# A change to a kernel

A Trainium2 kernel in Tile. Each change is traced through the code before it is run; then its result is given, and at the end why.

## The inputs

From the reference program:

~~~python
D_MODEL = 1024
BATCH = 1
SEQ = 512
DEPTH = 2
GRID_W = 64
CTX_LEN = 256
HEAD_DIM = 64
ATTN_DIM = D_MODEL // 2
N_Q_HEADS = ATTN_DIM // HEAD_DIM
N_KV_HEADS = N_Q_HEADS // 4
Q_PER_KV = N_Q_HEADS // N_KV_HEADS
KV_DIM = N_KV_HEADS * HEAD_DIM
GMLP_DIM = D_MODEL - ATTN_DIM
GMLP_GROUP_DIM = 128
N_GMLP_GROUPS = GMLP_DIM // GMLP_GROUP_DIM
CHUNK = 128
MIX_DIM = ATTN_DIM + GMLP_DIM
IN_DIM = ATTN_DIM + 2 * KV_DIM + 2 * GMLP_DIM
FF_DIM = 4 * D_MODEL
Q_BLOCK = 128
ROPE_THETA = 10000.0
EPS = 1e-6
N_MOD = 6
kernel_name = "hybrid_gmlp_gqa_prefix_dit"
_drawn_inputs = setup_inputs
def setup_inputs(seed: int = 0) -> dict:
    key = jax.random.key(seed)
    ks = jax.random.split(key, 17)
    f32 = jnp.float32
    nrm = lambda k, shape, s: (jax.random.normal(k, shape, f32) * s)
    gain = lambda k, shape: 1.0 + 0.02 * jax.random.normal(k, shape, f32)
    return {
        "x": nrm(ks[0], (BATCH, SEQ, D_MODEL), 1.0),
        "c": nrm(ks[1], (BATCH, D_MODEL), 1.0),
        "ctx": nrm(ks[2], (BATCH, CTX_LEN, D_MODEL), 1.0),
        "c_ctx": nrm(ks[3], (D_MODEL,), 1.0),
        "w_mod": nrm(ks[4], (DEPTH, D_MODEL, N_MOD * D_MODEL), D_MODEL ** -0.5),
        "b_mod": nrm(ks[5], (DEPTH, N_MOD * D_MODEL), 0.02),
        "norm1_g": gain(ks[6], (DEPTH, D_MODEL)),
        "w_in": nrm(ks[7], (DEPTH, D_MODEL, IN_DIM), D_MODEL ** -0.5),
        "q_norm_g": gain(ks[8], (DEPTH, HEAD_DIM)),
        "k_norm_g": gain(ks[9], (DEPTH, HEAD_DIM)),
        "gmlp_norm_g": gain(ks[10], (DEPTH, GMLP_DIM)),
        "w_spatial": nrm(ks[11], (DEPTH, N_GMLP_GROUPS, CHUNK, CHUNK), CHUNK ** -0.5),
        "b_spatial": gain(ks[12], (DEPTH, N_GMLP_GROUPS, CHUNK)),
        "w_out": nrm(ks[13], (DEPTH, MIX_DIM, D_MODEL), MIX_DIM ** -0.5),
        "norm2_g": gain(ks[14], (DEPTH, D_MODEL)),
        "w_ff1": nrm(ks[15], (DEPTH, D_MODEL, FF_DIM), D_MODEL ** -0.5),
        "w_ff2": nrm(ks[16], (DEPTH, FF_DIM, D_MODEL), FF_DIM ** -0.5),
    }
def setup_inputs(seed=0):
    import zlib
    import numpy as np
    out = dict(_drawn_inputs(seed))
    spreads = {}
    factors = {'ctx': 3.367,
     'norm1_g': 4.145,
     'q_norm_g': 8.0,
     'k_norm_g': 8.0,
     'gmlp_norm_g': 7.095,
     'b_spatial': 7.271,
     'norm2_g': 2.863}
    for name, (base, spread) in spreads.items():
        noise = np.random.default_rng([zlib.crc32(name.encode()), seed]).standard_normal(out[name].shape)
        drawn = base * np.exp(spread * noise) if base else spread * noise
        out[name] = __import__('jax').numpy.asarray(drawn.astype(out[name].dtype))
    for name, factor in factors.items():
        out[name] = (out[name] * factor).astype(out[name].dtype)
    return out
~~~

## The kernel

This version passes the check below. Lines that stand in the diff are not repeated here, as marked.

~~~python
from contextlib import ExitStack
import numpy as np
import concourse.bass as bass
import concourse.tile as tile
from concourse import mybir
from concourse._compat import with_exitstack
F32 = mybir.dt.float32
F32R = mybir.dt.float32r
I32 = mybir.dt.int32
AF = mybir.ActivationFunctionType
ALU = mybir.AluOpType
AX = mybir.AxisListType
D = 1024
KT = 8
SEQ = 512
CTX = 256
T = SEQ + CTX
DEPTH = 2
HD = 64
EPS = 1e-6
GELU_A = 0.044715
# ... lines 22 to 31 stand in the diff
    tmp = ctx.enter_context(tc.tile_pool(name="tmp", bufs=1))
    psum = ctx.enter_context(tc.tile_pool(name="psum", bufs=1, space=bass.MemoryType.PSUM))
    seq = [0]
    def nm(s):
        seq[0] += 1
        return f"{s}_{seq[0]}"
    def unit(tag, shape, dt=F32R):
        return units.tile(shape, dt, tag=tag, name=nm(tag))
    def tw(shape, dt=F32):
        return tmp.tile(shape, dt, tag="w", name=nm("w"), bufs=3)
    def tsm(shape, dt=F32):
# ... lines 43 to 64 stand in the diff
        yi = small(n, I32)
        vec.tensor_scalar(yi, sh, -1.0, 1597463007.0, op0=ALU.mult, op1=ALU.add)
        y = yi.bitcast(F32)
        t = small(n)
        for _ in range(3):
            vec.tensor_tensor(out=t, in0=y, in1=y, op=ALU.mult)
            vec.scalar_tensor_tensor(out=t, in0=t, scalar=-0.5, in1=v, op0=ALU.mult, op1=ALU.mult)
            vec.scalar_tensor_tensor(out=y, in0=t, scalar=1.5, in1=y, op0=ALU.add, op1=ALU.mult)
        return y
    c1 = const.tile([128, 280], F32, name="c1")
    nc.sync.dma_start(c1, pk1)
    P1 = lambda k: c1[:, PK1[k][0]:PK1[k][1]]
# ... lines 77 to 89 stand in the diff
    S4 = const.tile([128, 8, 4], F32R, name="S4")
    for i in range(2):
        act.copy(S4[:, :, i], sc[:, i, :])
# ... lines 93 to 153 stand in the diff
                ts = slice((tp * 2 + t) * 128, (tp * 2 + t + 1) * 128)
# ... lines 155 to 183 stand in the diff
            vec.tensor_scalar_mul(g, g, s)
            for hf in range(2):
# ... lines 186 to 202 stand in the diff
        Q = [unit(f"B{3 + i}", [128, 2, T]) for i in range(4)]
        def qk(ps4, tp, nh, which):
            sq = tsm([128, 2, nh, 64])
# ... lines 206 to 213 stand in the diff
                vec.tensor_tensor(out=t1, in0=ps4, in1=bcast(G[:, which, 0, tp * 2:tp * 2 + 2, :]), op=ALU.mult)
                t2 = tsm([128, 2, nh, 64])
                for hf in range(2):
                    o, i = slice(hf * 32, hf * 32 + 32), slice(32 - hf * 32, 64 - hf * 32)
                    vec.tensor_tensor(out=t2[:, :, :, o], in0=ps4[:, :, :, i], in1=bcast(G[:, which, 1, tp * 2:tp * 2 + 2, o]), op=ALU.mult)
                vec.tensor_tensor(out=t1, in0=t1, in1=t2, op=ALU.add)
# ... lines 220 to 225 stand in the diff
            vec.tensor_tensor(out=stk[:, :, :, 64:128], in0=t1, in1=stk[:, :, :, 0:64].bitcast(F32), op=ALU.subtract)
# ... lines 227 to 266 stand in the diff
            if dst is None:
                dst = t
# ... lines 269 to 288 stand in the diff
                    vec.bn_stats(out=st[:, i, :], in_=v[:, i * 128:i * 128 + 128])
                    vec.bn_aggr(out=mv[:, i, :], in_=st[:, i, :])
                ve = small(4)
                vec.tensor_scalar(ve, mv[:, :, 1], 4 * EPS, None, op0=ALU.add)
                r = rsqrt(ve, 4)
                for i in range(4):
# ... lines 295 to 422 stand in the diff
    A = lambda a: np.asarray(a)
    C = np.ascontiguousarray
    f = np.float32
    L = DEPTH
    o = {}
    xt = np.concatenate([A(x)[0].T, A(ctx)[0].T], axis=1)
    o["xT"] = C(xt.reshape(4, 2, 128, T).transpose(0, 2, 1, 3))
    col = lambda v: A(v).reshape(-1, 128).T
    ng = np.stack([A(norm1_g), A(norm2_g)], 1)
    o["pk1"] = C(np.concatenate([col(A(c)[0]), col(c_ctx), col(b_mod), col(ng), col(gmlp_norm_g), np.eye(128, dtype=f)], axis=1))
    perm = np.arange(64).reshape(2, 2, 16).transpose(1, 0, 2).reshape(64)
    rows = lambda a: np.broadcast_to(a[:, None, :], (L, 128, a.shape[-1]))
    o["pk2"] = C(np.concatenate([rows(A(q_norm_g)[:, perm]), rows(A(k_norm_g)[:, perm]), rows(A(b_spatial).reshape(L, 512))], axis=2))
    r = np.repeat(np.arange(SEQ // 64, dtype=f), 64)
    cl = np.tile(np.arange(64, dtype=f), SEQ // 64)
    inv = (10000.0 ** (-np.arange(16, dtype=f) / 16)).astype(f)
    ang = np.stack([r[:, None] * inv, cl[:, None] * inv], axis=1).astype(f).reshape(4, 128, 32)
    o["rope"] = C(np.stack([np.cos(ang), np.sin(ang)]).astype(f).transpose(2, 0, 1, 3))
    o["wsT"] = C(A(w_spatial).transpose(0, 3, 1, 2).reshape(L, 128, 512))
    o["w_mod"] = C(A(w_mod).reshape(L, 4, 2, 128, 12, 512).transpose(0, 4, 1, 3, 2, 5).reshape(L, 12, 4, 128, 1024))
    w = A(w_in)
    wq = w[:, :, 0:512].reshape(L, D, 8, 64)[..., perm].reshape(L, D, 512)
    wk = w[:, :, 512:640].reshape(L, D, 2, 64)[..., perm].reshape(L, D, 128)
    wt = np.concatenate([wk, w[:, :, 640:768], wq, w[:, :, 1280:1792]], axis=2)
    o["w_tok"] = C(wt.reshape(L, 2, 4, 128, 5, 256).transpose(0, 4, 1, 3, 2, 5).reshape(L, 5, 2, 128, 1024))
    o["w_u"] = C(w[:, :, 768:1280].reshape(L, 8, 128, 4, 128).transpose(0, 3, 2, 1, 4).reshape(L, 4, 128, 1024))
    wo = A(w_out).reshape(L, 2, 4, 128, 4, 256).transpose(0, 1, 4, 3, 2, 5).reshape(L, 2, 4, 128, 1024)
    o["w_out"] = C(wo[:, ::-1])
    o["w_ff1"] = C(A(w_ff1).reshape(L, 8, 128, 32, 128).transpose(0, 3, 2, 1, 4).reshape(L, 32, 128, 1024))
    o["w_ff2"] = C(A(w_ff2).reshape(L, 8, 4, 128, 4, 256).transpose(0, 1, 4, 3, 2, 5).reshape(L, 8, 4, 128, 1024))
    return o
def kernel(**inputs):
    import concourse.bacc as _bacc
    from concourse.bass_utils import run_bass_kernel_spmd as _run
    nc = _bacc.Bacc("TRN2", target_bir_lowering=False, num_devices=1)
    lay = _layout(**inputs)
    arrays, args = {}, []
    for name in _ORDER:
        a = lay[name]
        arrays[f"in_{name}"] = a
        args.append(nc.dram_tensor(f"in_{name}", a.shape, mybir.dt.from_np(a.dtype), kind="ExternalInput").ap())
    out = nc.dram_tensor("out_T", (8, 128, SEQ), F32, kind="ExternalOutput").ap()
    with tile.TileContext(nc) as tc:
        trunk(tc, *args, out)
    r = _run(nc, [arrays], core_ids=[0])
    o = np.asarray(r.results[0]["out_T"]).reshape(D, SEQ)
    return np.ascontiguousarray(o.T)[None]
~~~

## The check

Each version is built for the chip and then run in the instruction-level simulator with its race detector on. The run must end, and the outputs must be finite and agree with the reference within bounds. A version can fail by a data race, a semaphore race, a deadlock, NaN or inf, wrong values, a read of memory that it has not written, or a refusal by the build. The simulator fills memory that was never written with NaN and refuses most reads of bytes that still belong to an earlier tile. Tile gives a tile its slot at its first write; tiles of one tag take their slots in the order in which the code first writes them, while other ready work may be reordered; a deadlock over slots is found when the kernel is built.

## Change 1, to the kernel above

~~~diff
--- before.py
+++ after.py
@@ -22,10 +22,75 @@
 GELU_S = GELU_A * float(np.sqrt(2.0 / np.pi))
 PK1 = {"c": (0, 8), "cc": (8, 16), "bmod": (16, 112), "ng": (112, 144), "gn": (144, 152), "ident": (152, 280)}
 PK2 = {"qg": (0, 64), "kg": (64, 128), "bs": (128, 640)}
+class Flow:
+    def __init__(self):
+        self.vt = 0.0
+        self.todo = []
+        self.n = 0
+        self.fillers = []
+        self.busy = False
+    def defer(self, delay, fn):
+        self.n += 1
+        self.todo.append((self.vt + delay, self.n, fn))
+        self.todo.sort(key=lambda e: e[:2])
+    def tick(self, ns=0.0):
+        self.vt += ns
+        if self.busy:
+            return
+        self.busy = True
+        while self.todo and self.todo[0][0] <= self.vt:
+            self.todo.pop(0)[2]()
+        self.busy = False
+    def fill(self, until):
+        while self.vt < until:
+            if not self.fillers:
+                nxt = min([until] + [e[0] for e in self.todo])
+                self.vt = max(self.vt, nxt)
+            else:
+                try:
+                    next(self.fillers[0])
+                except StopIteration:
+                    self.fillers.pop(0)
+            self.tick()
+    def drain(self):
+        while self.todo:
+            self.fill(self.todo[0][0] + 1e-6)
+    def run_fillers(self):
+        while self.fillers:
+            self.fill(self.vt + 1.0)
+def block_order():
+    o = [("mod", 0, j, kb) for j in (0, 2, 1, 3) for kb in range(4)]
+    mod = lambda l, j: [("mod", l, j, kb) for kb in range(4)]
+    tok = lambda l, g: [("tok", l, g, kb) for kb in range(2)]
+    for l in range(DEPTH):
+        o += tok(l, 0)
+        if l == 0:
+            o += mod(0, 4) + mod(0, 5)
+        o += tok(l, 1) + tok(l, 2)
+        o += [("u", l, m) for m in range(4)]
+        o += tok(l, 3) + tok(l, 4)
+        o += [("out", l, 0, nb) for nb in range(4)]
+        if l == 0:
+            for j in range(6, 12):
+                o += mod(0, j)
+        o += [("out", l, 1, nb) for nb in range(4)]
+        o += [("ff1", l, m) for m in range(4)]
+        nm = list(range(12))
+        for ch in range(8):
+            if ch < 7:
+                o.append(("ff1", l, ch * 4 + 4))
+            o += [("ff2", l, ch, nb) for nb in range(4)]
+            if ch < 7:
+                o += [("ff1", l, ch * 4 + 4 + i) for i in range(1, 4)]
+            if l + 1 < DEPTH and ch < 6:
+                for j in nm[ch * 2:ch * 2 + 2]:
+                    o += mod(l + 1, j)
+    return o
 @with_exitstack
 def trunk(ctx: ExitStack, tc: tile.TileContext, xT, pk1, pk2, rope, wsT, w_mod, w_tok, w_u, w_out, w_ff1, w_ff2, outT):
     nc = tc.nc
     vec, act, pe, pool_e = nc.vector, nc.scalar, nc.tensor, nc.gpsimd
+    fl = Flow()
     const = ctx.enter_context(tc.tile_pool(name="const", bufs=1))
     units = ctx.enter_context(tc.tile_pool(name="units", bufs=1))
     ring = ctx.enter_context(tc.tile_pool(name="ring", bufs=1))
@@ -43,22 +108,47 @@
         return tmp.tile(shape, dt, tag="s", name=nm("s"), bufs=3)
     def tk(shape, dt=F32R):
         return tmp.tile(shape, dt, tag="k", name=nm("k"), bufs=1)
-    def small(n, dt=F32, tag="m", bufs=16):
+    def small(n, dt=F32, tag="m", bufs=9):
         return tmp.tile([128, n], dt, tag=tag, name=nm(tag), bufs=bufs)
     def pa():
-        return psum.tile([128, 1024], F32, tag="a", name=nm("pa"), bufs=3)
+        return psum.tile([128, 1024], F32, tag="a", name=nm("pa"), bufs=2)
     def pb(shape=(128, 512)):
         return psum.tile(list(shape), F32, tag="b", name=nm("pb"), bufs=2)
+    def pt(shape=(128, 512)):
+        return psum.tile(list(shape), F32, tag="t", name=nm("pt"), bufs=2)
+    def mm(out, a, b, start, stop, n):
+        pe.matmul(out, a, b, start=start, stop=stop)
+        fl.vt += max(n / 2.4, 113.0) + 3.0
     def split(hi, lo, src):
         act.copy(hi, src)
         vec.tensor_tensor(out=lo, in0=src, in1=hi.bitcast(F32), op=ALU.subtract)
-    def wblock(src):
-        raw = ring.tile([128, 1024], F32, tag="raw", name=nm("raw"), bufs=3)
-        nc.sync.dma_start(raw, src)
-        hi = ring.tile([128, 1024], F32R, tag="hi", name=nm("hi"), bufs=4)
-        lo = ring.tile([128, 1024], F32R, tag="lo", name=nm("lo"), bufs=4)
-        split(hi, lo, raw)
+    order = block_order()
+    dram = {"mod": w_mod, "tok": w_tok, "u": w_u, "out": w_out, "ff1": w_ff1, "ff2": w_ff2}
+    state = {"pos": 0, "live": 0}
+    ready = []
+    RING = 4
+    def pump():
+        while state["live"] < RING and state["pos"] < len(order):
+            key = order[state["pos"]]
+            src = dram[key[0]]
+            for i in key[1:]:
+                src = src[i]
+            raw = ring.tile([128, 1024], F32, tag="raw", name=nm("raw"), bufs=3)
+            nc.sync.dma_start(raw, src)
+            hi = ring.tile([128, 1024], F32R, tag="hi", name=nm("hi"), bufs=RING)
+            lo = ring.tile([128, 1024], F32R, tag="lo", name=nm("lo"), bufs=RING)
+            split(hi, lo, raw)
+            ready.append((key, hi, lo))
+            state["pos"] += 1
+            state["live"] += 1
+    def take(*key):
+        pump()
+        k, hi, lo = ready.pop(0)
+        assert k == key, (k, key)
         return hi, lo
+    def release(n=1):
+        state["live"] -= n
+        pump()
     def rsqrt(v, n):
         sh = small(n, I32)
         vec.tensor_scalar(sh, v.bitcast(I32), 1, None, op0=ALU.logical_shift_right)
@@ -77,13 +167,11 @@
     ident = P1("ident")
     ones = const.tile([128, 128], F32, name="ones")
     pool_e.memset(ones, 1.0)
-    cs = const.tile([128, 2, 4, 32], F32, name="cs")
     X = [unit(f"X{i}", [128, 2, T], F32) for i in range(4)]
     for i in range(4):
         nc.scalar.dma_start(X[i], xT[i])
-    nc.scalar.dma_start(cs, rope)
     xk = lambda k: X[k // 2][:, k % 2, :]
-    sc = const.tile([128, 2, 8], F32, name="silu")
+    sc = tsm([128, 2, 8])
     act.activation(sc, c1[:, 0:16], AF.Tanh, scale=0.5)
     vec.scalar_tensor_tensor(out=sc, in0=sc, scalar=1.0, in1=c1[:, 0:16].rearrange("p (c k) -> p c k", c=2), op0=ALU.add, op1=ALU.mult)
     vec.tensor_scalar_mul(sc, sc, 0.5)
@@ -93,61 +181,87 @@
         vec.tensor_tensor(out=S4[:, :, 2 + i], in0=sc[:, i, :], in1=S4[:, :, i].bitcast(F32), op=ALU.subtract)
     modT = [const.tile([128, 48, 2], F32, name=f"modT{l}") for l in range(DEPTH)]
     Amod = [[const.tile([128, 8, 2], F32, name=f"A{l}{w}") for w in range(2)] for l in range(DEPTH)]
-    def mod_chunk(l, j):
+    def mod_chunk(l, j, lag=1200.0):
         ps = pb()
         n = 0
         for kb in range(4):
-            hi, lo = wblock(w_mod[l, j, kb])
+            hi, lo = take("mod", l, j, kb)
             for k2 in range(2):
                 for w in (hi, lo):
-                    pe.matmul(ps[0:4, :], S4[:, kb * 2 + k2, :], w[:, k2 * 512:(k2 + 1) * 512], start=n == 0, stop=n == 15)
+                    mm(ps[0:4, :], S4[:, kb * 2 + k2, :], w[:, k2 * 512:(k2 + 1) * 512], n == 0, n == 15, 512)
                     n += 1
+            release()
+            if kb < 3:
+                yield
         sm = tsm([4, 512])
         act.copy(sm, ps[0:4, :])
-        pt = pb((128, 4, 4))
-        for m in range(4):
-            pe.transpose(pt[:, m, :], sm[:, m * 128:(m + 1) * 128], ident[0:4, 0:4])
-        tb = small(8).rearrange("p (a b) -> p a b", b=2)
-        b0 = PK1["bmod"][0] + l * 48 + j * 4
-        vec.tensor_tensor(out=tb, in0=pt[:, :, 0:2], in1=c1[:, b0:b0 + 4].unsqueeze(2).broadcast_to([128, 4, 2]), op=ALU.add)
-        vec.tensor_tensor(out=modT[l][:, j * 4:j * 4 + 4, :], in0=pt[:, :, 2:4], in1=tb, op=ALU.add)
-        if j // 2 in (1, 4):
-            w, k0 = (0 if j // 2 == 1 else 1), (j % 2) * 4
-            g0 = PK1["ng"][0] + (l * 2 + w) * 8 + k0
-            vec.scalar_tensor_tensor(out=Amod[l][w][:, k0:k0 + 4, :], in0=modT[l][:, j * 4:j * 4 + 4, :], scalar=1.0,
-                                     in1=c1[:, g0:g0 + 4].unsqueeze(2).broadcast_to([128, 4, 2]), op0=ALU.add, op1=ALU.mult)
-    def norm_stats(off, n):
-        nt = n // 128
-        acc = tw([128, n])
-        for k in range(KT):
+        def fin():
+            p4 = pt((128, 4, 4))
+            for m in range(4):
+                pe.transpose(p4[:, m, :], sm[:, m * 128:(m + 1) * 128], ident[0:4, 0:4])
+            tb = small(8).rearrange("p (a b) -> p a b", b=2)
+            b0 = PK1["bmod"][0] + l * 48 + j * 4
+            vec.tensor_tensor(out=tb, in0=p4[:, :, 0:2], in1=c1[:, b0:b0 + 4].unsqueeze(2).broadcast_to([128, 4, 2]), op=ALU.add)
+            vec.tensor_tensor(out=modT[l][:, j * 4:j * 4 + 4, :], in0=p4[:, :, 2:4], in1=tb, op=ALU.add)
+            if j // 2 in (1, 4):
+                w, k0 = (0 if j // 2 == 1 else 1), (j % 2) * 4
+                g0 = PK1["ng"][0] + (l * 2 + w) * 8 + k0
+                vec.scalar_tensor_tensor(out=Amod[l][w][:, k0:k0 + 4, :], in0=modT[l][:, j * 4:j * 4 + 4, :], scalar=1.0,
+                                         in1=c1[:, g0:g0 + 4].unsqueeze(2).broadcast_to([128, 4, 2]), op0=ALU.add, op1=ALU.mult)
+        if lag:
+            fl.defer(lag, fin)
+        else:
+            fin()
+        yield
+    def run(gen):
+        for _ in gen:
+            fl.tick()
+    class Norm:
+        def __init__(self, l, w, off, n, cond):
+            self.l, self.w, self.off, self.n, self.cond = l, w, off, n, cond
+            self.acc = None
+        def step(self, k):
+            off, n = self.off, self.n
             if k == 0:
-                act.activation(acc, xk(0)[:, off:off + n], AF.Square)
-                continue
+                tg = "acc0" if off == 0 else "acc1"
+                self.acc = tmp.tile([128, n], F32, tag=tg, name=nm(tg), bufs=1)
+                act.activation(self.acc, xk(0)[:, off:off + n], AF.Square)
+                return
             sq = tsm([128, n])
             act.activation(sq, xk(k)[:, off:off + n], AF.Square)
-            vec.tensor_tensor(out=acc, in0=acc, in1=sq, op=ALU.add)
-        ps = pb()
-        for t in range(nt):
-            pe.matmul(ps[:, t:t + 1], acc[:, t * 128:(t + 1) * 128], ones[:, 0:1], start=True, stop=True)
-        v = small(nt)
-        vec.tensor_scalar(v, ps[:, 0:nt], 1.0 / D, EPS, op0=ALU.mult, op1=ALU.add)
-        r = rsqrt(v, nt)
-        dg = tw([128, nt, 128])
-        vec.tensor_tensor(out=dg, in0=ident.unsqueeze(1).broadcast_to([128, nt, 128]), in1=r.unsqueeze(2).broadcast_to([128, nt, 128]), op=ALU.mult)
-        bc = pb()
-        pe.matmul(bc[:, 0:n], ones, dg.rearrange("p a b -> p (a b)"), start=True, stop=True)
-        return bc
-    def norm_apply(l, w, h, off, n, cond, bc):
-        for k in range(KT):
-            t = tsm([128, n])
-            B = modT[l][:, w * 24 + k, cond:cond + 1]
-            vec.scalar_tensor_tensor(out=t, in0=xk(k)[:, off:off + n], scalar=Amod[l][w][:, k, cond:cond + 1], in1=bc[:, 0:n], op0=ALU.mult, op1=ALU.mult)
-            act.activation(h[k][:, 0, off:off + n], t, AF.Identity, bias=B)
-            vec.scalar_tensor_tensor(out=h[k][:, 1, off:off + n], in0=t, scalar=B, in1=h[k][:, 0, off:off + n].bitcast(F32), op0=ALU.add, op1=ALU.subtract)
-    def norm(l, w, h, off, n, cond):
-        norm_apply(l, w, h, off, n, cond, norm_stats(off, n))
+            vec.tensor_tensor(out=self.acc, in0=self.acc, in1=sq, op=ALU.add)
+        def sums(self):
+            n = self.n
+            nt = n // 128
+            ps = pt()
+            for t in range(nt):
+                pe.matmul(ps[:, t:t + 1], self.acc[:, t * 128:(t + 1) * 128], ones[:, 0:1], start=True, stop=True)
+            v = small(nt)
+            vec.tensor_scalar(v, ps[:, 0:nt], 1.0 / D, EPS, op0=ALU.mult, op1=ALU.add)
+            r = rsqrt(v, nt)
+            self.dg = tw([128, nt, 128])
+            vec.tensor_tensor(out=self.dg, in0=ident.unsqueeze(1).broadcast_to([128, nt, 128]), in1=r.unsqueeze(2).broadcast_to([128, nt, 128]), op=ALU.mult)
+        def bcast(self):
+            self.bc = pt()
+            pe.matmul(self.bc[:, 0:self.n], ones, self.dg.rearrange("p a b -> p (a b)"), start=True, stop=True)
+        def apply(self, h):
+            l, w, off, n, cond = self.l, self.w, self.off, self.n, self.cond
+            for k in range(KT):
+                t = tsm([128, n])
+                B = modT[l][:, w * 24 + k, cond:cond + 1]
+                vec.scalar_tensor_tensor(out=t, in0=xk(k)[:, off:off + n], scalar=Amod[l][w][:, k, cond:cond + 1], in1=self.bc[:, 0:n], op0=ALU.mult, op1=ALU.mult)
+                act.activation(h[k][:, 0, off:off + n], t, AF.Identity, bias=B)
+                vec.scalar_tensor_tensor(out=h[k][:, 1, off:off + n], in0=t, scalar=B, in1=h[k][:, 0, off:off + n].bitcast(F32), op0=ALU.add, op1=ALU.subtract)
+        def finish_later(self, d0, d1, h):
+            def one():
+                self.sums()
+                fl.defer(d1, two)
+            def two():
+                self.bcast()
+                self.apply(h)
+            fl.defer(d0, one)
     def proj_tok(l, grp, h, npair, sink):
-        wb = [wblock(w_tok[l, grp, kb]) for kb in range(2)]
+        wb = [take("tok", l, grp, kb) for kb in range(2)]
         for tp in range(npair):
             ps = pb((128, 2, 256))
             for t in range(2):
@@ -155,29 +269,41 @@
                 n = 0
                 for k in range(KT):
                     hi, lo = wb[k // 4]
-                    cs_ = slice((k % 4) * 256, (k % 4 + 1) * 256)
+                    c = slice((k % 4) * 256, (k % 4 + 1) * 256)
                     for a, b in ((h[k][:, 0, ts], hi), (h[k][:, 0, ts], lo), (h[k][:, 1, ts], hi)):
-                        pe.matmul(ps[:, t, :], a, b[:, cs_], start=n == 0, stop=n == 23)
+                        mm(ps[:, t, :], a, b[:, c], n == 0, n == 23, 256)
                         n += 1
+                    if k % 4 == 3:
+                        if tp == npair - 1 and t == 1:
+                            release()
+                        fl.tick()
             sink(tp, ps)
-    PARTS = {0: ((0, 512), (512, 256)), 1: ((0, 512),)}
-    def fm_mms(ps, pairs, part):
-        off, n = part
+            fl.tick()
+    DENSE = {0: ((0, 384), (384, 384)), 1: ((0, 512),)}
+    def fm_mms(dst, pairs, off, n):
         tot, i = 3 * len(pairs), 0
         for whi, wlo, rhi, rlo in pairs:
             for a, b in ((whi, rhi), (whi, rlo), (wlo, rhi)):
-                pe.matmul(ps[:, off:off + n], a, b[:, off:off + n], start=i == 0, stop=i == tot - 1)
+                mm(dst, a, b[:, off:off + n], i == 0, i == tot - 1, n)
                 i += 1
-    outdma = []
-    def layer(l):
+    def w8(wb, R):
+        whi, wlo = wb
+        return [(whi[:, k * 128:k * 128 + 128], wlo[:, k * 128:k * 128 + 128], R[k][:, 0, :], R[k][:, 1, :]) for k in range(KT)]
+    def w4(wb, m, R):
+        whi, wlo = wb
+        o = (m % 2) * 128
+        return [(whi[:, k * 256 + o:k * 256 + o + 128], wlo[:, k * 256 + o:k * 256 + o + 128], R[k][:, 0, :], R[k][:, 1, :]) for k in range(4)]
+    def layer(l, h, nxt):
         last = l == DEPTH - 1
         TQ = SEQ if last else T
         NP = TQ // 256
-        parts = PARTS[l]
-        ncond = 1 if last else 2
+        dense = DENSE[l]
+        nd, dn = len(dense), dense[0][1]
         k2 = const.tile([128, 640], F32, tag="k2", name=nm("k2"))
         nc.scalar.dma_start(k2, pk2[l])
         P2 = lambda k: k2[:, PK2[k][0]:PK2[k][1]]
+        cs = tsm([128, 2, 4, 32])
+        nc.scalar.dma_start(cs, rope)
         G = const.tile([128, 2, 2, 4, 64], F32, tag="G", name=nm("G"))
         for i, nme, s in ((0, "qg", HD ** -0.5), (1, "kg", 1.0)):
             g = P2(nme).rearrange("p (a b) -> p a b", a=2)
@@ -186,17 +312,6 @@
                 gb = lambda a: g[:, a, :].unsqueeze(1).broadcast_to([128, 4, 32])
                 vec.tensor_tensor(out=G[:, i, 0, :, hf * 32:hf * 32 + 32], in0=cs[:, 0], in1=gb(hf), op=ALU.mult)
                 vec.scalar_tensor_tensor(out=G[:, i, 1, :, hf * 32:hf * 32 + 32], in0=cs[:, 1], scalar=(-1.0, 1.0)[hf], in1=gb(1 - hf), op0=ALU.mult, op1=ALU.mult)
-        h = [unit(f"A{k}", [128, 2, T]) for k in range(8)]
-        norm(l, 0, h, 0, SEQ, 0)
-        norm(l, 0, h, SEQ, CTX, 1)
-        if l == 0:
-            mods = [4, 5, 6, 7, 8, 9, 10, 11]
-        else:
-            mods = []
-        def more_mod(n):
-            for _ in range(n):
-                if mods:
-                    mod_chunk(l, mods.pop(0))
         kA = unit("B0", [128, 2, T])
         kB = unit("B1", [128, 2, T])
         V = unit("B2", [128, 6, 2, 128])
@@ -206,8 +321,6 @@
             act.activation(sq, ps4, AF.Square)
             ss = small(2 * nh)
             vec.tensor_reduce(out=ss.rearrange("p (a b) -> p a b", b=nh), in_=sq, axis=AX.X, op=ALU.add)
-            vec.tensor_scalar(ss, ss, 1.0 / HD, EPS, op0=ALU.mult, op1=ALU.add)
-            r = rsqrt(ss, 2 * nh)
             t1 = tw([128, 2, nh, 64])
             if tp < 2:
                 bcast = lambda a: a.unsqueeze(2).broadcast_to([128, 2, nh, a.shape[-1]])
@@ -220,6 +333,8 @@
             else:
                 g = P2(("qg", "kg")[which]).unsqueeze(1).unsqueeze(1).broadcast_to([128, 2, nh, 64])
                 vec.tensor_tensor(out=t1, in0=ps4, in1=g, op=ALU.mult)
+            vec.tensor_scalar(ss, ss, 1.0 / HD, EPS, op0=ALU.mult, op1=ALU.add)
+            r = rsqrt(ss, 2 * nh)
             vec.tensor_tensor(out=t1, in0=t1, in1=r.rearrange("p (a b) -> p a b", b=nh).unsqueeze(3).broadcast_to([128, 2, nh, 64]), op=ALU.mult)
             stk = tk([128, 2, nh, 192 if which else 128])
             act.copy(stk[:, :, :, 0:64], t1)
@@ -227,40 +342,36 @@
             if which:
                 act.copy(stk[:, :, :, 128:192], t1)
             return stk
+        def turn(stk, tp, plan):
+            for dst, hs in plan:
+                p = pt()
+                for i, (hh, c0) in enumerate(hs):
+                    for t in range(2):
+                        o = i * 256 + t * 128
+                        pe.transpose(p[:, o:o + 128], stk[:, t, hh, c0:c0 + 128].bitcast(F32), ident)
+                act.copy(dst[:, :, tp * 256:tp * 256 + 256], p.rearrange("p (h t) -> p h t", h=2))
+            fl.vt += 110.0 * 4 * len(plan)
         def sink_kv(tp, ps):
             stk = qk(ps[:, :, 0:128].rearrange("p t (h d) -> p t h d", d=64), tp, 2, 1)
             vps = ps[:, :, 128:256].rearrange("p t (h d) -> p t h d", d=64)
             vd = V[:, tp * 2:tp * 2 + 2]
             act.copy(vd[:, :, :, 0:64], vps)
             vec.tensor_tensor(out=vd[:, :, :, 64:128], in0=vps, in1=vd[:, :, :, 0:64].bitcast(F32), op=ALU.subtract)
-            pt = pa()
-            for i in range(2):
-                for hh in range(2):
-                    for t in range(2):
-                        o = i * 512 + hh * 256 + t * 128
-                        pe.transpose(pt[:, o:o + 128], stk[:, t, hh, i * 64:i * 64 + 128].bitcast(F32), ident)
-            for i, dst in enumerate((kA, kB)):
-                act.copy(dst[:, :, tp * 256:tp * 256 + 256], pt[:, i * 512:i * 512 + 512].rearrange("p (h t) -> p h t", h=2))
+            fl.defer(LAG_QK, lambda: turn(stk, tp, [(kA, [(0, 0), (1, 0)]), (kB, [(0, 64), (1, 64)])]))
         def sink_q(grp):
             def f(tp, ps):
                 stk = qk(ps.rearrange("p t (h d) -> p t h d", d=64), tp, 4, 0)
-                pt = pa()
-                for hh in range(4):
-                    for t in range(2):
-                        o = hh * 256 + t * 128
-                        pe.transpose(pt[:, o:o + 128], stk[:, t, hh, :].bitcast(F32), ident)
-                for i in range(2):
-                    act.copy(Q[grp * 2 + i][:, :, tp * 256:tp * 256 + 256], pt[:, i * 512:i * 512 + 512].rearrange("p (h t) -> p h t", h=2))
+                fl.defer(LAG_QK, lambda: turn(stk, tp, [(Q[grp * 2 + i], [(2 * i, 0), (2 * i + 1, 0)]) for i in range(2)]))
             return f
         proj_tok(l, 0, h, 3, sink_kv)
-        more_mod(1)
+        if l == 0:
+            run(mod_chunk(0, 4))
+            run(mod_chunk(0, 5))
         proj_tok(l, 1, h, NP, sink_q(0))
-        more_mod(1)
         proj_tok(l, 2, h, NP, sink_q(1))
-        more_mod(2)
         U = [unit(f"C{i}", [128, 2, T], F32) for i in range(2)]
-        def gelu2(dst, src, n):
-            t = tsm([128, n])
+        def gelu2(dst, src, shape):
+            t = tsm(shape)
             act.activation(t, src, AF.Square)
             vec.scalar_tensor_tensor(out=t, in0=t, scalar=1.0 / GELU_A, in1=src, op0=ALU.add, op1=ALU.mult)
             act.activation(t, t, AF.Tanh, scale=GELU_S)
@@ -269,20 +380,21 @@
             vec.scalar_tensor_tensor(out=dst, in0=t, scalar=1.0, in1=src, op0=ALU.add, op1=ALU.mult)
             return dst
         for m in range(4):
-            whi, wlo = wblock(w_u[l, m])
+            wb = take("u", l, m)
             ps = pa()
-            for off, n in parts:
-                fm_mms(ps, [(whi[:, k * 128:k * 128 + 128], wlo[:, k * 128:k * 128 + 128], h[k][:, 0, :], h[k][:, 1, :]) for k in range(KT)], (off, n))
-                gelu2(U[m // 2][:, m % 2, off:off + n], ps[:, off:off + n], n)
-        more_mod(2)
-        wr = ring.tile([128, 1024], F32, tag="raw", name=nm("raw"), bufs=3)
-        nc.sync.dma_start(wr[:, 0:512], wsT[l])
+            for i, (off, n) in enumerate(dense):
+                fm_mms(ps[:, i * 512:i * 512 + n], w8(wb, h), off, n)
+                fl.tick()
+                gelu2(U[m // 2][:, m % 2, off:off + n], ps[:, i * 512:i * 512 + n], [128, n])
+            release()
+            fl.tick()
+        wr = ring.tile([128, 512], F32, tag="raw", name=nm("raw"), bufs=3)
+        nc.sync.dma_start(wr, wsT[l])
         ws = const.tile([128, 2, 512], F32R, tag="ws", name=nm("ws"))
-        split(ws[:, 0, :], ws[:, 1, :], wr[:, 0:512])
+        split(ws[:, 0, :], ws[:, 1, :], wr)
         def sink_g(gp):
             def f(tp, ps):
-                src = ps.rearrange("p t n -> p (t n)")
-                v = gelu2(None, src, 512)
+                v = gelu2(None, ps.rearrange("p t n -> p (t n)"), [128, 512])
                 st = small(24, tag="bn", bufs=2).rearrange("p (a b) -> p a b", b=6)
                 mv = small(8, tag="mv", bufs=2).rearrange("p (a b) -> p a b", b=2)
                 for i in range(4):
@@ -295,128 +407,233 @@
                     vec.tensor_scalar(v[:, i * 128:i * 128 + 128], v[:, i * 128:i * 128 + 128], mv[:, i, 0:1], r[:, i:i + 1], op0=ALU.subtract, op1=ALU.mult)
                 vg = tk([128, 2, 512])
                 split(vg[:, 0, :], vg[:, 1, :], v)
-                mx = pb((128, 2, 256))
-                for g in range(2):
-                    for t in range(2):
-                        c = slice(t * 256 + g * 128, t * 256 + g * 128 + 128)
-                        w = slice((gp * 2 + g) * 128, (gp * 2 + g) * 128 + 128)
-                        for i, (a, b) in enumerate(((0, 0), (0, 1), (1, 0))):
-                            pe.matmul(mx[:, g, t * 128:t * 128 + 128], vg[:, a, c], ws[:, b, w], start=i == 0, stop=i == 2)
-                e = tsm([128, 2, 256])
-                for g in range(2):
-                    G_ = gp * 2 + g
-                    g0 = PK1["gn"][0] + l * 4 + G_
-                    vec.scalar_tensor_tensor(out=e[:, g, :].rearrange("p (t q) -> p t q", t=2), in0=mx[:, g, :].rearrange("p (t q) -> p t q", t=2),
-                                             scalar=c1[:, g0:g0 + 1], in1=P2("bs")[:, G_ * 128:G_ * 128 + 128].unsqueeze(1).broadcast_to([128, 2, 128]),
-                                             op0=ALU.mult, op1=ALU.add)
-                u = U[gp][:, :, tp * 256:tp * 256 + 256]
-                vec.scalar_tensor_tensor(out=u, in0=e, scalar=0.5, in1=u, op0=ALU.mult, op1=ALU.mult)
+                def mixing():
+                    mx = pt((128, 2, 256))
+                    for g in range(2):
+                        for t in range(2):
+                            c = slice(t * 256 + g * 128, t * 256 + g * 128 + 128)
+                            w = slice((gp * 2 + g) * 128, (gp * 2 + g) * 128 + 128)
+                            for i, (a, b) in enumerate(((0, 0), (0, 1), (1, 0))):
+                                mm(mx[:, g, t * 128:t * 128 + 128], vg[:, a, c], ws[:, b, w], i == 0, i == 2, 128)
+                    e = tsm([128, 2, 256])
+                    for g in range(2):
+                        G_ = gp * 2 + g
+                        g0 = PK1["gn"][0] + l * 4 + G_
+                        vec.scalar_tensor_tensor(out=e[:, g, :].rearrange("p (t q) -> p t q", t=2), in0=mx[:, g, :].rearrange("p (t q) -> p t q", t=2),
+                                                 scalar=c1[:, g0:g0 + 1], in1=P2("bs")[:, G_ * 128:G_ * 128 + 128].unsqueeze(1).broadcast_to([128, 2, 128]),
+                                                 op0=ALU.mult, op1=ALU.add)
+                    u = U[gp][:, :, tp * 256:tp * 256 + 256]
+                    vec.scalar_tensor_tensor(out=u, in0=e, scalar=0.5, in1=u, op0=ALU.mult, op1=ALU.mult)
+                fl.defer(LAG_G, mixing)
             return f
         for gp in range(2):
             proj_tok(l, 3 + gp, h, NP, sink_g(gp))
-        more_mod(8)
         GM = []
-        for g in range(4):
-            gm = unit(f"A{g}", [128, 2, T])
-            split(gm[:, 0, 0:TQ], gm[:, 1, 0:TQ], U[g // 2][:, g % 2, 0:TQ])
-            GM.append(gm)
-        AT = Q
-        def attn_block(j, blk, pti):
+        def make_gm():
+            for g in range(4):
+                gm = unit(f"A{g}", [128, 2, T])
+                src = U[g // 2][:, g % 2, 0:TQ]
+                act.copy(gm[:, 0, 0:TQ], src)
+                pool_e.tensor_tensor(out=gm[:, 1, 0:TQ], in0=src, in1=gm[:, 0, 0:TQ].bitcast(F32), op=ALU.subtract)
+                GM.append(gm)
+        def gate(i, m, off, n, src):
+            for a, b, cond in ((0, SEQ, 0), (SEQ, T, 1)):
+                s, e = max(a, off), min(b, off + n)
+                if s < e:
+                    xs = xk(m)[:, s:e]
+                    vec.scalar_tensor_tensor(out=xs, in0=src[:, s - off:e - off], scalar=modT[l][:, i * 8 + m, cond:cond + 1], in1=xs, op0=ALU.mult, op1=ALU.add)
+        def proj4(keys, R, i, passes, bank, post=None):
+            wbs = {}
+            for pi, parts in enumerate(passes):
+                for m in range(8):
+                    if m // 2 not in wbs:
+                        wbs[m // 2] = take(*keys, m // 2)
+                    if bank == "a":
+                        p = pa()
+                    for q, (off, n) in enumerate(parts):
+                        if bank == "a":
+                            dst = p[:, q * 512:q * 512 + n]
+                        else:
+                            dst = pb()[:, 0:n]
+                        fm_mms(dst, w4(wbs[m // 2], m, R), off, n)
+                        gate(i, m, off, n, dst)
+                        if pi == len(passes) - 1 and q == len(parts) - 1 and m % 2:
+                            release()
+                        if post:
+                            post(m, off)
+                        yield
+        def attn_tile(j, blk, hh, qt, st):
             kvh = j // 2
             ctxq = blk == 2
             koff, nk = (SEQ, CTX) if ctxq else (0, T)
             nkt = nk // 128
-            mix = tmp.tile([128, 256], F32, tag="mix", name=nm("mix"), bufs=1)
-            for hh in range(2):
-                pth = unit(f"A{4 + 2 * (hh)}", [128, nkt, 256])
-                ptl = unit(f"A{5 + 2 * (hh)}", [128, nkt, 256])
-                for qt in range(2):
-                    qs = slice(blk * 256 + qt * 128, blk * 256 + qt * 128 + 128)
-                    ps = pa()
-                    for o in range(0, nk, 512):
-                        n = min(512, nk - o)
-                        for i, kk in enumerate((kA, kB)):
-                            pe.matmul(ps[:, o:o + n], Q[j][:, hh, qs], kk[:, kvh, koff + o:koff + o + n], start=i == 0, stop=i == 1)
-                    nmx = small(1)
-                    vec.tensor_reduce(out=nmx, in_=ps[:, 0:nk], axis=AX.X, op=ALU.max, negate=True)
-                    p = tw([128, nk])
-                    sm = small(1)
-                    act.activation(p, ps[:, 0:nk], AF.Exp, bias=nmx, accum_out=sm)
-                    rc = small(1)
-                    vec.reciprocal(rc, sm)
-                    vec.tensor_scalar_mul(p, p, rc)
-                    pt = pa()
-                    for kt in range(nkt):
-                        pe.transpose(pt[:, kt * 128:kt * 128 + 128], p[:, kt * 128:kt * 128 + 128], ident)
-                    pv_ = pt[:, 0:nk].rearrange("p (a b) -> p a b", b=128)
-                    d = slice(qt * 128, qt * 128 + 128)
-                    act.copy(pth[:, :, d], pv_)
-                    vec.tensor_tensor(out=ptl[:, :, d], in0=pv_, in1=pth[:, :, d].bitcast(F32), op=ALU.subtract)
+            qs = slice(blk * 256 + qt * 128, blk * 256 + qt * 128 + 128)
+            ps = pa()
+            for o in range(0, nk, 512):
+                n = min(512, nk - o)
+                for i, kk in enumerate((kA, kB)):
+                    mm(ps[:, o:o + n], Q[j][:, hh, qs], kk[:, kvh, koff + o:koff + o + n], i == 0, i == 1, n)
+            nmx = small(1)
+            vec.tensor_reduce(out=nmx, in_=ps[:, 0:nk], axis=AX.X, op=ALU.max, negate=True)
+            p = tw([128, nk])
+            sm = small(1)
+            act.activation(p, ps[:, 0:nk], AF.Exp, bias=nmx, accum_out=sm)
+            rc = small(1)
+            vec.reciprocal(rc, sm)
+            (pool_e if SCALE_POOL else vec).tensor_scalar_mul(p, p, rc)
+            def second():
+                if qt == 0:
+                    st[hh] = (unit(f"A{4 + 2 * hh}", [128, nkt, 256]), unit(f"A{5 + 2 * hh}", [128, nkt, 256]))
+                pth, ptl = st[hh]
+                d = slice(qt * 128, qt * 128 + 128)
+                step = min(3, nkt)
+                for k0 in range(0, nkt, step):
+                    tp_ = pt()
+                    for kt in range(k0, k0 + step):
+                        pe.transpose(tp_[:, (kt - k0) * 128:(kt - k0) * 128 + 128], p[:, kt * 128:kt * 128 + 128], ident)
+                    src = tp_[:, 0:step * 128].rearrange("p (a b) -> p a b", b=128)
+                    act.copy(pth[:, k0:k0 + step, d], src)
+                    vec.tensor_tensor(out=ptl[:, k0:k0 + step, d], in0=src, in1=pth[:, k0:k0 + step, d].bitcast(F32), op=ALU.subtract)
+                fl.vt += 110.0 * nkt
+                if qt == 1:
+                    fl.defer(LAG_PV, third)
+            def third():
+                if hh == 0:
+                    st["mix"] = tmp.tile([128, 256], F32, tag="mix", name=nm("mix"), bufs=1)
+                mix = st["mix"]
+                pth, ptl = st[hh]
                 o = pb()
                 n = 0
                 for kt in range(nkt):
-                    for pt_ in (pth, ptl):
-                        pe.matmul(o[:, 0:256], V[:, koff // 128 + kt, kvh, :], pt_[:, kt, :], start=n == 0, stop=n == 2 * nkt - 1)
+                    for s in (pth, ptl):
+                        mm(o[:, 0:256], V[:, koff // 128 + kt, kvh, :], s[:, kt, :], n == 0, n == 2 * nkt - 1, 256)
                         n += 1
                 t = tmp.tile([64, 256], F32, tag="pv", name=nm("pv"), bufs=1)
                 act.copy(t, o[64:128, 0:256])
                 vec.tensor_tensor(out=mix[hh * 64:hh * 64 + 64, :], in0=o[0:64, 0:256], in1=t, op=ALU.add)
-            b = slice(blk * 256, blk * 256 + 256)
-            split(AT[j][:, 0, b], AT[j][:, 1, b], mix)
-        for j in range(4):
-            for blk in range(NP):
-                attn_block(j, blk, 0)
-        def gate(i, m, off, n, ps):
-            cond = 0 if off == 0 else 1
-            xs = xk(m)[:, off:off + n]
-            vec.scalar_tensor_tensor(out=xs, in0=ps[:, off:off + n], scalar=modT[l][:, i * 8 + m, cond:cond + 1], in1=xs, op0=ALU.mult, op1=ALU.add)
-        def proj4(dram, R, i, orders, post=None):
-            wb = [wblock(dram[nb]) for nb in range(4)]
-            for ms, ps_parts in orders:
-                for m in ms:
-                    whi, wlo = wb[m // 2]
-                    ps = pa()
-                    for part in ps_parts:
-                        fm_mms(ps, [(whi[:, kk * 256 + (m % 2) * 128:kk * 256 + (m % 2) * 128 + 128], wlo[:, kk * 256 + (m % 2) * 128:kk * 256 + (m % 2) * 128 + 128],
-                                     R[kk][:, 0, :], R[kk][:, 1, :]) for kk in range(4)], part)
-                        gate(i, m, part[0], part[1], ps)
-                        if post:
-                            post(m, part)
-        proj4(w_out[l, 0], GM, 2, [(range(8), parts)])
-        proj4(w_out[l, 1], AT, 2, [(range(8), (p,)) for p in parts])
-        h2 = [unit(f"A{k}", [128, 2, T]) for k in range(8)]
-        norm(l, 1, h2, 0, SEQ, 0)
+                if hh == 1:
+                    b = slice(blk * 256, blk * 256 + 256)
+                    split(Q[j][:, 0, b], Q[j][:, 1, b], mix)
+            fl.defer(LAG_T if not ctxq else LAG_TC, second)
+        def attention(blks, period):
+            for j in range(4):
+                for blk in blks:
+                    st = {}
+                    for hh in range(2):
+                        for qt in range(2):
+                            t0 = fl.vt
+                            attn_tile(j, blk, hh, qt, st)
+                            fl.tick()
+                            fl.fill(t0 + period)
+        def gm_out():
+            fl.drain_local = True
+            make_gm()
+            yield from proj4(("out", l, 0), GM, 2, [[p] for p in ()] or [dense], "b")
+        def later_mods():
+            if l == 0:
+                for j in range(6, 12):
+                    yield from mod_chunk(0, j)
+        fl.drain()
+        fl.fillers = [gm_out(), later_mods()]
+        attention((0, 1), PERIOD[l])
+        n2 = [Norm(l, 1, *p) for p in (((0, 512, 0), (512, 256, 1)) if not last else ((0, 256, 0), (256, 256, 0)))]
         if not last:
-            norm(l, 1, h2, SEQ, CTX, 1)
-        nmods = list(range(12)) if not last else []
+            fl.run_fillers()
+            fl.fillers = [proj4(("out", l, 1), Q, 2, [[(0, 512)], [(512, 256)]], "b", lambda m, off: outpost(m, off))]
+        h2 = []
+        def outpost(m, off):
+            nr = n2[0 if off == 0 else 1]
+            nr.step(m)
+            if m == 7:
+                if not h2:
+                    h2.extend(unit(f"A{k}", [128, 2, T]) for k in range(8))
+                nr.finish_later(LAG_N0, LAG_N1, h2)
+        if not last:
+            attention((2,), PERIOD_C)
+        fl.drain() if last else None
+        fl.run_fillers()
+        if last:
+            run(proj4(("out", l, 1), Q, 2, [[(0, 256)], [(256, 256)]], "b", outpost))
         hslots = [f"B{i}" for i in range(7)] + ["C0"]
+        H = {}
+        def relu2(m, src, off, n):
+            hd = H[m]
+            r = tw([128] + list(src.shape[1:]))
+            act.activation(r, src, AF.Relu)
+            hi = hd[:, 0, off:off + n]
+            lo = hd[:, 1, off:off + n]
+            if len(src.shape) == 3:
+                hi, lo = (a.rearrange("p (a b) -> p a b", a=src.shape[1]) for a in (hi, lo))
+            act.activation(hi, r, AF.Square)
+            vec.tensor_tensor(out=r, in0=r, in1=r, op=ALU.mult)
+            vec.tensor_tensor(out=lo, in0=r, in1=hi.bitcast(F32), op=ALU.subtract)
+        def ff1_first():
+            wbs = [take("ff1", l, m) for m in range(4)]
+            for m in range(4):
+                H[m] = unit(hslots[m], [128, 2, T])
+            for pi, nr in enumerate(n2):
+                for m in range(4):
+                    ps = pb()
+                    fm_mms(ps[:, 0:nr.n], w8(wbs[m], h2), nr.off, nr.n)
+                    relu2(m, ps[:, 0:nr.n], nr.off, nr.n)
+                    if pi == 1:
+                        release()
+                    fl.tick()
+                fl.drain()
+        def ff1(m):
+            wb = take("ff1", l, m)
+            ps = pa()
+            H[m] = unit(hslots[m % 8], [128, 2, T])
+            for i, (off, n) in enumerate(dense):
+                fm_mms(ps[:, i * 512:i * 512 + n], w8(wb, h2), off, n)
+                if i == nd - 1:
+                    release()
+                fl.tick()
+            src = ps.rearrange("p (a b) -> p a b", a=2)[:, 0:nd, 0:dn] if nd > 1 else ps[:, 0:dn]
+            relu2(m, src, 0, TQ)
+        fl.drain_until_h = True
+        while not h2 or fl.todo:
+            fl.drain()
+        ff1_first()
         for ch in range(8):
-            H = []
-            for mm in range(4):
-                m = ch * 4 + mm
-                whi, wlo = wblock(w_ff1[l, m])
-                ps = pa()
-                for part in parts:
-                    fm_mms(ps, [(whi[:, k * 128:k * 128 + 128], wlo[:, k * 128:k * 128 + 128], h2[k][:, 0, :], h2[k][:, 1, :]) for k in range(KT)], part)
-                hd = unit(hslots[m % 8], [128, 2, T])
-                r = tw([128, TQ])
-                act.activation(r, ps[:, 0:TQ], AF.Relu)
-                act.activation(hd[:, 0, 0:TQ], r, AF.Square)
-                vec.tensor_tensor(out=r, in0=r, in1=r, op=ALU.mult)
-                vec.tensor_tensor(out=hd[:, 1, 0:TQ], in0=r, in1=hd[:, 0, 0:TQ].bitcast(F32), op=ALU.subtract)
-                H.append(hd)
-            end = ch == 7
-            def post(m, part):
-                if end and last:
-                    nc.sync.dma_start(outT[m], xk(m)[:, 0:SEQ])
-            proj4(w_ff2[l, ch], H, 5, [(range(8), (p,)) for p in parts] if end else [(range(8), parts)], post)
-            for _ in range(2):
-                if nmods and not end:
-                    mod_chunk(l + 1, nmods.pop(0))
+            if ch < 7:
+                ff1(ch * 4 + 4)
+            R = [H.pop(ch * 4 + kk) for kk in range(4)]
+            if ch < 7:
+                run(proj4(("ff2", l, ch), R, 5, [list(dense)], "a"))
+                for i in range(1, 4):
+                    ff1(ch * 4 + 4 + i)
+            elif last:
+                run(proj4(("ff2", l, ch), R, 5, [list(dense)], "a", lambda m, off: nc.sync.dma_start(outT[m], xk(m)[:, 0:SEQ])))
+            else:
+                n1 = [Norm(l + 1, 0, 0, 512, 0), Norm(l + 1, 0, 512, 256, 1)]
+                def post(m, off):
+                    nr = n1[0 if off == 0 else 1]
+                    nr.step(m)
+                    if m == 7:
+                        if not nxt:
+                            nxt.extend(unit(f"A{k}", [128, 2, T]) for k in range(8))
+                        nr.finish_later(LAG_N0, LAG_N1, nxt)
+                run(proj4(("ff2", l, ch), R, 5, [[(0, 512)], [(512, 256)]], "b", post))
+            if not last and ch < 6:
+                for j in range(ch * 2, ch * 2 + 2):
+                    run(mod_chunk(l + 1, j))
+    LAG_QK, LAG_G, LAG_T, LAG_TC, LAG_PV, LAG_N0, LAG_N1 = 5400.0, 5400.0, 4200.0, 3500.0, 2200.0, 1800.0, 2200.0
+    PERIOD, PERIOD_C, SCALE_POOL = (3500.0, 2700.0), 1500.0, True
+    first = [Norm(0, 0, 0, 512, 0), Norm(0, 0, 512, 256, 1)]
     for j in (0, 2, 1, 3):
-        mod_chunk(0, j)
-    for l in range(DEPTH):
-        layer(l)
+        run(mod_chunk(0, j, 0.0))
+    h0 = [unit(f"A{k}", [128, 2, T]) for k in range(8)]
+    for nr in first:
+        for k in range(KT):
+            nr.step(k)
+        nr.sums()
+        nr.bcast()
+        nr.apply(h0)
+    h1 = []
+    layer(0, h0, h1)
+    fl.drain()
+    layer(1, h1, None)
 _ORDER = ["xT", "pk1", "pk2", "rope", "wsT", "w_mod", "w_tok", "w_u", "w_out", "w_ff1", "w_ff2"]
 def _layout(x, c, ctx, c_ctx, w_mod, b_mod, norm1_g, w_in, q_norm_g, k_norm_g, gmlp_norm_g, w_spatial, b_spatial,
             w_out, norm2_g, w_ff1, w_ff2):
~~~

### Trace

1. Hunks in order.
 - `Flow` and `block_order`: a build-time virtual clock that delays emission of code, and a fixed list of weight blocks.
 - Pools: `m` goes from 16 to 9 slots, PSUM `a` from 3 to 2, and `t` (2) is new. `pump/take/release` replace `wblock`.
 - `cs` and `sc` move to tag `s`. `mod_chunk` becomes a generator with a deferred `fin`. `Norm` uses tags `acc0/acc1`.
 - `proj_tok` ticks the clock, and `turn` and `mixing` are deferred with `stk` and `vg` on tag `k` (1 slot).
 - Attention is split into scores, `second` and `third`. `p` is scaled on GpSimd, as is the GM low part.
 - `proj4` becomes a generator. In layer 0 the second half of the out projection is a filler of `attention((2,))`, and its `post` allocates `h2` on tags A0..A7.
 - `ff1_first`, `ff1` and the last ff2 with the next norm are rearranged.

2. PSUM: `a` is 2 x 4 KiB = 4 banks, `b` 2 and `t` 2, making 8 banks or 16 KiB. It fits exactly.

3. SBUF bytes per partition.
 - Units: 21 x 6144 = 129024. Ring: 3 x 4096 + 8 x 4096 = 45056.
 - const: 1120 + 512 + 128 + 768 + 256 + 2560 + 4096 + 4096 = 13536.
 - tmp: w 9216, s 6144, k 4096, m 9 x 32 = 288, bn and mv 256, acc 3072, mix and pv 2048, making 25120.
 - The sum is 212736 against about 212,800, so about 100 bytes remain on the printed shapes.

4. Does `take` meet its key order? Layer 0 takes tok 0, mod 4 and 5, tok 1 and 2, u, tok 3 and 4, out 0, mod 6..11, out 1, ff1 0..3, then per chunk ff1, ff2, three ff1 and two mods (no mods in chunk 6, only ff2 in chunk 7). `block_order` appends the same sequence. Two-pass `proj4` holds four blocks, which equals RING, and releases in the last pass after the final use. Closed.

5. Can the single `k` slot be claimed by a second `stk` before the deferred `turn` of the first? A `tp` costs 48 matmuls x max(106.7, 113) + 3 = 116, which is 5568. The lag is 5400, and `fl.tick()` at `k % 4 == 3`, t = 1, k = 7 stands at +5568, just before `sink(tp, ps)`. So `turn` is emitted first. `mixing` has the same lag and the same spacing.

6. GpSimd operands: `p`, `rc`, `U` and `gm` are all in SBUF. The Trainium skill's PSUM page bars GpSimd from PSUM, and none of these is there.

7. Attention of blocks 0 and 1, layer 0: are its results emitted before the filler that reads them? Scores cost 2 x 216.3 + 2 x 116 = 665. `second` comes 4200 later and costs 660, and `third` 2200 after that costs 1392. The fillers hold 16 steps of 12 x 163 = 1956, then 24 mod steps of 865. Run by hand, tile 1 takes two out steps, and from tile 3 each pair of tiles takes three. The 16 are used up by tile 10, and the mods run from tile 11, four per pair in the end, and finish at tile 21 of 32. So the fillers are empty at the end, and `fl.run_fillers()` does nothing. Tile 32's `second` is due at t0 + 4865, but the loop leaves at t0 + 3500.

8. The next line installs `proj4(("out", l, 1), Q, 2, [[(0, 512)], [(512, 256)]], "b", ...)` with no `fl.drain()` between. The first block-2 tile costs 2 x 116 = 232, reaching t0 + 3732. `fill` then emits step m = 0, which reads `Q[0..3]` columns 0:512. The `third` with `split(Q[3]..., mix)` for columns 256:512 is emitted later. Those matmuls therefore read the rotated queries instead of attention output. That is one fault: wrong values.

9. Block 2 itself: how many filler steps run per tile? With period 1500, a tile's own work is 232 plus events of 220 (`second`) and 464 (`third`), normally below 1500, so each `fill` emits at least one step. Only the left-over `third` of 1392 can use up a tile. A pass-0 step costs 12 x 216.3 = 2596, a pass-1 step 1392. Pass 0 has eight steps, so m = 7 is emitted by about tile 8 or 9 of 16. Pass 1 starts right after and reads `Q[2]` and `Q[3]` columns 512:768, while the `split` calls of j = 2 and 3 have not been emitted. This is wrong for context tokens too.

10. At m = 7 of pass 0, `outpost` does `h2.extend(unit(f"A{k}", ...) for k in range(8))` and `finish_later`. `one` comes 1800 later and `two` 2200 after that, and `apply(h2)` then makes the first writes of A0..A7. That is about 4000 units after tile 8 or 9, near tile 11 or 12, with tiles spaced about 1600 to 2800.

11. Who else uses A4..A7? `second` for qt = 0 makes `unit(f"A{4 + 2 * hh}", ...)` and `unit(f"A{5 + 2 * hh}", ...)`. Tiles 13 and 15 (j = 3) run `second` 3732 after they start, well after `apply(h2)`. So in code order `h2[4..7]` are written first, then the `pth`/`ptl` of j = 3 in the same one-slot tags.

12. When is `h2[4]` released? Its accessors are `apply` and every `w8(wb, h2)` matmul, up to ff1 block 31. So `pth` of tile 13 waits for all of ff1.

13. Can ff1 finish without it? `hslots` puts H[2] on tag B2, where `V = unit("B2", ...)` lies, and H[3] on B3, where Q[0] lies. V is read by `third` of tiles 13 to 16: `V[:, koff // 128 + kt, kvh, :]`. V is released only after those reads, which need `pth`, which needs `h2[4]` released. ff1 block 2 must write its `hd[:, 0, ...]` into B2. Its `r` stays in a `w` slot, later `tw` tiles run out of the three slots, PSUM is not emptied, and ff1 cannot reach block 31.

14. Could reordering break this cycle? Same-tag first writes keep code order, so `pth` cannot overtake `h2[4]`, nor can H[2] overtake V. ff2 of chunk 0 also needs H[2]. The cycle V -> `third` -> `pth` -> `h2[4]` -> ff1 -> H[2] -> V stays closed on any schedule.

15. Remaining places. Layer 1 calls `fl.drain()` and runs out 1 after attention, so neither fault recurs. `dg` and `p` share three `w` slots, but the oldest `second` is due before `two`, so that alone would clear.

16. Weighing: the slot cycle over A4..A7 and B2 is certain and is met when the kernel is built, before any value is computed. The stale reads of Q would give wrong values only if the build finished. The forecast is a deadlock, with wrong values as the second possibility.

Verdict before the run: it deadlocks (chance of passing: 4 in 100).

### Result

The version deadlocked.

~~~text
DeadlockException: Deadlock detected!
Tile A6_965_4572 (needed by I-4577, InstTensorCopy from kernel.py::495) is waiting for a slot of tag 'A6' of pool 'units' (bufs=1); all of that tag's slots are held by A6_907_4363.
Tile pt_991_4657 (needed by I-4658, InstMatmult from kernel.py::493) is waiting for a slot of tag 't' of pool 'psum' (bufs=2); all of that tag's slots are held by pt_967_4574, pt_978_4616.
Tile hi_1009_4732 (needed by I-4734, InstTensorCopy from kernel.py::123) is waiting for a slot of tag 'hi' of pool 'ring' (bufs=4); all of that tag's slots are held by hi_709_3627, hi_930_4447, hi_962_4565, hi_986_4648.
Tile raw_1060_5051 (needed by I-5052, InstDMACopy from kernel.py::137) is waiting for a slot of tag 'raw' of pool 'ring' (bufs=3); all of that tag's slots are held by raw_1008_4730, raw_1050_4979, raw_1055_5015.
Tile w_1004_4710 (needed by I-4712, InstActivation from kernel.py::480) is waiting for a slot of tag 'w' of pool 'tmp' (bufs=3); all of that tag's slots are held by w_970_4584, w_981_4626, w_994_4667.
If the tiles on a line above must be live at the same time, raise bufs= for their tag or give some of them another tag.
  line 682, in kernel: with tile.TileContext(nc) as tc:
~~~

## Trying a fix

Steps 10 to 14 found it: A6_907 is h2[6], and A6_965 a later context `pth` for hh=1. Steps 8 and 9 add stale Q reads. The repair drains first, keeps seven pass-0 steps as filler, and emits m = 7 and pass 1 only after all context attention.

~~~diff
--- before.py
+++ after.py
@@ -540,5 +540,7 @@
         if not last:
             fl.run_fillers()
-            fl.fillers = [proj4(("out", l, 1), Q, 2, [[(0, 512)], [(512, 256)]], "b", lambda m, off: outpost(m, off))]
+            fl.drain()
+            out1 = proj4(("out", l, 1), Q, 2, [[(0, 512)], [(512, 256)]], "b", lambda m, off: outpost(m, off))
+            fl.fillers = [(next(out1) for _ in range(7))]
         h2 = []
         def outpost(m, off):
@@ -551,6 +553,9 @@
         if not last:
             attention((2,), PERIOD_C)
-        fl.drain() if last else None
+        fl.drain()
         fl.run_fillers()
+        if not last:
+            fl.fillers = [out1]
+            fl.run_fillers()
         if last:
             run(proj4(("out", l, 1), Q, 2, [[(0, 256)], [(256, 256)]], "b", outpost))
~~~

Every `pth` and `ptl` now precedes `h2` on A4..A7, and every context `split` precedes pass 1, so the slot cycle and both stale reads go. The paused `proj4` holds four weight blocks, equal to RING, while nothing else takes one. No tile is added; the SBUF sum stays about 100 bytes under the limit. The main risk is a fault later in the change, in the norms or ff1, that the deadlock hid. Chance of passing: 84 in 100.

The patched version passed the check.

The run confirms that the patched version builds and passes; it was not run on a chip. The patch cures the slot fault and orders the reads of Q, though no run tested the drain or the split of the passes alone. It gives up emitting m = 7, the norm and pass 1 during context attention. Holding m = 7 itself is more order than needed: of what that step leads to, only the writes of `h2` had to wait for the context `pth` and `ptl`. Pass 1 had to wait for the context `split` calls, whose results it reads.

## Why change 1 failed

The deciding rule is that tiles of one tag are first written in code order; it comes from the stated check. A long-lived `h2` tile on a one-slot tag therefore blocks each later attention tile of that tag, and its readers, the ff1 matmuls, can go on only while `relu2` gets shared w slots to empty their PSUM tiles.

Those w slots are likely held by `p` tiles that wait for transposes, and the transposes wait for t slots that the blocked `second` cannot empty. Every `relu2` takes its `r` from tag w behind the waiting `Exp` tile, so ff1 cannot finish.

Before the change, the loop over `attn_block` ended before the first attention output was projected and before `h2` was made.

On a chip. The build stops while the instructions are being ordered, so no program exists and nothing reaches a chip.

The trace in hindsight. The forecast was right: the version deadlocked. Steps 10, 12 and 14 hold as to the slot order.

Step 11's "Tiles 13 and 15" is incomplete. The message blocks an A6, so hh = 1, and no A4 waits before it; likely it is tile 11. By step 10's own count, its `second`, 3732 after its start, can also follow `apply`.

Step 13's "`r` stays in a `w` slot" does not describe this stall. The waiter is the `Exp` activation, the holders are likely `p` tiles, and `r` queues behind them. The loop therefore closes through t and w before the B2 link, which the message does not show.

The early reads of Q in steps 8 and 9 stayed hidden, since the build never finished. The patched version removes them with `fl.drain()` before the filler and with pass 1 after attention, but no run showed them alone.

To carry over. When emission is deferred or interleaved by a build-time clock, list the first writes of each tag in emission order. Check that no later tile of a tag waits for a slot whose release depends on that later tile's own work. Here the tag had one slot, and the dependence ran through the shared w and t slots.
